# A change to a kernel

A Trainium2 kernel in raw Bass. Each change is traced through the code before it is run; then its result is given, and at the end why.

## The inputs

From the reference program:

~~~python
D_MODEL = 2048
BATCH = 1
SEQ = 256
DEPTH = 2
CHUNK = 64
QBLOCK = 128
N_MEM = 256
EPS = 1e-6
NEG = -1e30
FOX_HEADS = 8
FOX_HEAD_DIM = 128
FOX_WIDTH = FOX_HEADS * FOX_HEAD_DIM
MLA_HEADS = 8
MLA_NOPE = 128
MLA_ROPE = 64
MLA_V = 128
MLA_Q_RANK = 512
MLA_KV_RANK = 256
MLA_WIDTH = MLA_HEADS * MLA_V
ROPE_THETA = 10000.0
GLA_HEADS = 4
GLA_KEY_WIDTH = D_MODEL // 2
GLA_VAL_WIDTH = D_MODEL
GLA_DV = GLA_VAL_WIDTH // GLA_HEADS
GLA_GATE_RANK = 16
GLA_TAU = 16.0
MEM_HEADS = 4
MEM_HEAD_DIM = 128
MEM_WIDTH = MEM_HEADS * MEM_HEAD_DIM
EVEN_SIZES = (FOX_WIDTH, FOX_WIDTH, FOX_WIDTH, FOX_HEADS, FOX_WIDTH,
              MLA_Q_RANK, MLA_KV_RANK, MLA_ROPE, MLA_WIDTH,
              MEM_WIDTH, MEM_WIDTH)
ODD_SIZES = (GLA_KEY_WIDTH, GLA_KEY_WIDTH, GLA_VAL_WIDTH, GLA_GATE_RANK, GLA_VAL_WIDTH,
             MEM_WIDTH, MEM_WIDTH)
EVEN_IN = sum(EVEN_SIZES)
ODD_IN = sum(ODD_SIZES)
EVEN_MIX = FOX_WIDTH + MLA_WIDTH + MEM_WIDTH
N_EVEN = (DEPTH + 1) // 2
~~~

The reference program's inputs, by name, type and shape:

~~~text
x: float32 [1, 256, 2048]
mem: float32 [1, 256, 2048]
positions: int32 [1, 256]
e_norm_w: float32 [1, 2048]
e_w_in: float32 [1, 2048, 6984]
e_fox_b_f: float32 [1, 8]
e_mla_q_norm_w: float32 [1, 512]
e_mla_w_uq: float32 [1, 512, 1536]
e_mla_kv_norm_w: float32 [1, 256]
e_mla_w_ukv: float32 [1, 256, 2048]
e_mem_norm_w: float32 [1, 2048]
e_w_mem_kv: float32 [1, 2048, 1024]
e_w_out: float32 [1, 2560, 2048]
o_norm_w: float32 [1, 2048]
o_w_in: float32 [1, 2048, 7184]
o_gla_w_a2: float32 [1, 16, 1024]
o_gla_b_a: float32 [1, 1024]
o_gla_norm_w: float32 [1, 512]
o_mem_norm_w: float32 [1, 2048]
o_w_mem_kv: float32 [1, 2048, 1024]
o_w_out: float32 [1, 2560, 2048]
final_norm_w: float32 [2048]
~~~

## The kernel

This version passes the check below. Parts that the changes do not touch are left out, as marked.

~~~python
from contextlib import ExitStack
import numpy as np
import concourse.bass as bass
from concourse import mybir
F32 = mybir.dt.float32
F32R = mybir.dt.float32r
BF16 = mybir.dt.bfloat16
I32 = mybir.dt.int32
ALU = mybir.AluOpType
ACT = mybir.ActivationFunctionType
AX = mybir.AxisListType
P = 128
D = 2048
SEQ = 256
TT = SEQ // P
EPS = 1e-6
NEG = -1e30
FOX_H, MLA_H, MEM_H, GLA_H = 8, 8, 4, 4
HD = 128
ROPE = 64
QRANK, KVRANK = 512, 256
MLA_Q, MLA_KV = HD + ROPE, 2 * HD
GLA_DK, GLA_DV = 256, 512
GRANK = 16
TAU = 16.0
CHUNK = 64
MEMW = MEM_H * HD
# ... lines 28 to 33 stand in the diff
E_FF = 3 * FOXW
E_FG = E_FF + FOX_H
E_CQ = E_FG + FOXW
E_CKV = E_CQ + QRANK
# ... lines 38 to 40 left out
O_GA = 2 * GLA_H * GLA_DK + GLA_H * GLA_DV
O_GG = O_GA + GRANK
O_MQ = O_GG + GLA_H * GLA_DV
# ... lines 44 to 54 stand in the diff
def plan_streams():
    full = [2 * c for c in range(8)]
# ... lines 57 to 74 stand in the diff
        Stream("uq", "e_mla_w_uq", [0, 2], [16, 18], pan(0, 3), 0, tr("cq", [0, 2])),
# ... lines 76 to 88 stand in the diff
        x.chunk0, x.panel0 = chunk, panel
        chunk += x.kc * x.n
        panel += x.n
    return s
STREAMS = plan_streams()
AT = {s.name: s for s in STREAMS}
CHUNKS = STREAMS[-1].chunk0 + STREAMS[-1].kc * STREAMS[-1].n
GATES = ("fg", "memg_e", "mg", "gg", "memg_o")
HEADS = ([("fox", h, 0) for h in range(FOX_H)] + [("mem", h, 0) for h in range(MEM_H)]
         + [("mla", h, 0) for h in range(MLA_H)] + [("mem", h, 1) for h in range(MEM_H)])
V_MEM0, V_MLA, V_MEM1 = FOX_H, FOX_H + MEM_H, FOX_H + MEM_H + MLA_H
NH = len(HEADS)
NORMS = ["mem", "x_e", "cq", "ckv", "x_o"] + [f"gla{i}" for i in range(GLA_H * TT)] + ["final"]
def plan_schedule():
    at = []
    def put(n, step, *arg):
        at.append((n, len(at), step, arg))
    def transposes(stage, js, first, per=2):
        for i, j in enumerate(js):
            put(first + i // per, "T", stage, j)
    def head(v, n, b=1, d=3, e=4):
        put(n, "A", v)
        put(n + b, "B", v)
# ... lines 112 to 118 stand in the diff
    put(c, "sq", "x_e")
    for j in range(16):
        put(c + j // 2, "S", "x_e", j)
# ... lines 122 to 136 stand in the diff
    transposes("mix_e", range(16, 20), c + 5)
    put(c + 3, "kr")
# ... lines 139 to 144 left out
    for i in range(4):
        last = c + 4 * i + 3
        put(last + (i < 3), "sq", "x_o", i)
        if i < 3:
# ... lines 149 to 171 stand in the diff
def plan_banks():
    tp, sc = {}, {}
    def tp_use(*key):
        tp[key] = len(tp)
# ... lines 176 to 183 stand in the diff
                tp_use("Ar", *arg)
        elif step == "B":
# ... lines 186 to 188 left out
        elif step in ("G0", "G1"):
# ... lines 190 to 194 left out
TP, SC = plan_banks()
# ... lines 196 to 200 left out
PANEL_OF = {s.chunk0 + s.kc * (i + 1) - 1: (s, i) for s in STREAMS for i in range(s.n)}
def lin(a, coef, q):
# ... lines 203 to 213 stand in the diff
        top = (nc.sbuf_base + 63) // 64 * 64
        def region(nbytes):
            nonlocal top
            at = top
            top += (nbytes + 63) // 64 * 64
            return at
        def place(name, shape, dt=F32, at=None):
            if at is None:
                at = region(int(np.prod(shape[1:])) * (2 if dt == BF16 else 4))
            return nc.alloc_sbuf_tensor_at(name, shape, dt, offset=at)
        xres = place("xres", [P, TT, D])
# ... lines 225 to 250 left out
        proj_at = region(32 * KB)
        proj = place("proj", [P, TT, 4096], F32, proj_at)
        mem_t = place("mem_t", [P, D // P, SEQ], F32, proj_at)
        mem_rows = place("mem_rows", [P, TT, D], F32, proj_at + 16 * KB)
        x_t = place("x_t", [P, D // P, SEQ], F32, proj_at + 16 * KB)
        mk = [place(f"mk{i}", [P, TT, MEMW], F32, region_1 + (16 + 20 * i) * KB) for i in range(2)]
        gain_row = place("gain_row", [P, D], F32, proj_at)
        y = place("y", [P, TT, D], F32, proj_at + 8 * KB)
        mk_at, mv_at = [region(4 * KB) for _ in range(2)], [region(4 * KB) for _ in range(2)]
        mkt = [place(f"mkt{i}", [P, MEM_H, SEQ], F32, mk_at[i]) for i in range(2)]
        mv = [place(f"mv{i}", [P, TT, MEMW], F32, mv_at[i]) for i in range(2)]
# ... lines 262 to 268 stand in the diff
        c_pos = place("c_pos", [P, SEQ], F32R, c_at)
        c_neg = place("c_neg", [P, SEQ], F32R, c_at + KB)
        q_rot_t = [place(f"q_rot_t{i}", [P, SEQ], F32, c_at + KB * i) for i in range(2)]
# ... lines 272 to 287 stand in the diff
        pos_f = place("pos_f", [P, TT])
        ssq = place("ssq", [P, len(NORMS), TT, 4])
        rms = place("rms", [P, len(NORMS), TT])
        rms_half = place("rms_half", [P, len(NORMS), TT])
        ntmp = place("ntmp", [P, TT, 4])
# ... lines 293 to 300 stand in the diff
        fz, fa, fs, fp = (place(f"fox_{n}", [FOX_H, SEQ], F32, s0 + 12 * KB + KB * i) for i, n in enumerate("zasp"))
        t_ang, t_n = (place(f"trig_{n}", [P, TT, ROPE // 2], F32, s0 + 18 * KB + KB * i)
# ... lines 303 to 312 stand in the diff
        acc = [bank[0:2], bank[2:4]]
# ... lines 314 to 317 left out
        def sem(name):
# ... lines 319 to 325 stand in the diff
        hi_ready, lo_ready = sem("hi_ready"), sem("lo_ready")
        chunk_used = sem("chunk_used")
        acc_free = [sem(f"acc_free{i}") for i in range(2)]
        tanh_ready = sem("tanh_ready")
        tp_ready = sem("tp_ready")
        tp_free = [sem(f"tp_free{i}") for i in range(2)]
        t_hi_ready = sem("t_hi_ready")
# ... lines 333 to 335 left out
        consts_ready, masks_ready, sel_ready = sem("consts_ready"), sem("masks_ready"), sem("sel_ready")
        sq_ready, rms_ready = sem("sq_ready"), sem("rms_ready")
        angle_ready, trig_ready = sem("angle_ready"), sem("trig_ready")
        rope_k_ready, rope_q_ready = sem("rope_k_ready"), sem("rope_q_ready")
        fox_abs_ready, fox_exp_ready, c_ready = sem("fox_abs_ready"), sem("fox_exp_ready"), sem("c_ready")
        gla_log_ready, gla_cum_ready, gla_exp_ready = (
            sem("gla_log_ready"), sem("gla_cum_ready"), sem("gla_exp_ready"))
        gla_end_ready, gla_decay_ready = sem("gla_end_ready"), sem("gla_decay_ready")
# ... lines 344 to 350 stand in the diff
            def link(ins):
                count[0] += 1
                ins.then_inc(s, 1)
                eng.wait_ge(s, count[0])
# ... lines 355 to 357 left out
        def wait_evac(eng, name, i=None):
            s = AT[name]
            m = s.panel0 + (s.n - 1 if i is None else i)
            eng.wait_ge(acc_free[m % 2], 2 * (m // 2) + 2)
# ... lines 362 to 396 left out
        def values(v, k):
            kind, h, layer = HEADS[v]
# ... lines 399 to 406 left out
            return {"fox": MIX_FOX, "mla": MIX_MLA, "mem": MIX_MEM}[kind] + h * HD
# ... lines 408 to 419 stand in the diff
            if s.name in ("mem_e", "mem_o"):
                layer = int(s.name == "mem_o")
                if i == 1:
# ... lines 423 to 433 stand in the diff
        def run_streams(eng, chunk, side_work, lag):
            def side(s, i, c, q):
                back = c - lag
                if q is None:
                    side_work(s.chunk0 + i * s.kc + back, None)
# ... lines 439 to 445 stand in the diff
                            side(s, i, c, q)
                        chunk(s, i, c, q)
                        if not lag:
# ... lines 449 to 458 stand in the diff
                        i += 1
            for n in range(CHUNKS - lag, CHUNKS + 1):
                side_work(n, None)
        def chunk_no(s, i, c, q):
# ... lines 463 to 490 stand in the diff
                        sp.dma_start(mem_rows[:, t, :],
                                     t_in["mem"][0, t * P:(t + 1) * P, :]).then_inc(mem_rows_in, 16)
                if n == 13:
                    sp.wait_ge(sq_ready, 1)
                    sp.dma_start(x_t[:, :, :], t_in["x_t"].rearrange("(k p) m -> p k m", p=P)).then_inc(x_t_in, 16)
# ... lines 496 to 502 stand in the diff
                    sp.wait_ge(gla_out_ready, GLA_H * TT)
# ... lines 504 to 513 stand in the diff
            g = nc.gpsimd
# ... lines 515 to 519 left out
            g.memset(ones[:, :], 1.0).then_inc(consts_ready, 1)
# ... lines 521 to 557 left out
            norm(3, 1, KVRANK)
# ... lines 559 to 565 stand in the diff
                                  proj[:, t, kc:kc + H2], proj[:, t, kc + H2:kc + ROPE],
# ... lines 567 to 586 left out
            for i in range(GLA_H * TT):
# ... lines 588 to 590 left out
                g.tensor_tensor(rms[:, k + i, 0:1], ntmp[:, 0, 2:3], rms[:, 4, i % TT:i % TT + 1],
                                ALU.mult).then_inc(rms_ready, 1)
            norm(len(NORMS) - 1, 4, D)
        @block.scalar
# ... lines 595 to 609 stand in the diff
                if n >= RING:
                    act.wait_ge(chunk_used, chunk_no(s, i, c, q) - RING + 1)
                a.activation(slot(hi, s, i, c), slot(raw, s, i, c), ACT.Copy).then_inc(hi_ready, 1)
            def move_out(s, i, q):
                if s.name.startswith("out"):
                    return
                act.wait_ge(chunk_used, chunk_no(s, i, s.kc - 1, q) + 1)
# ... lines 617 to 661 left out
            def step_t(stage, j):
                u = TP["T", stage, j]
                act.wait_ge(tp_ready, u + 1)
                if stage == "mix_o" and j == 0:
                    act.wait_ge(sel_ready, 1)
                a.activation(act_hi[region_of(stage)][:, slot_of(stage, j), :], tp("T", stage, j)[:, 0:SEQ],
# ... lines 668 to 681 stand in the diff
                kind, h, _ = HEADS[v]
                scale = float((HD + ROPE) ** -0.5 if kind == "mla" else HD ** -0.5)
                if v >= 2:
                    act.wait_ge(score_ready, v - 1)
                act.wait_ge(tp_ready, TP["A", v] + 1)
# ... lines 687 to 693 left out
                if ("Ar", v) in TP:
# ... lines 695 to 697 left out
                    a.activation(q_rot_t[h // 2 % 2][:, :], tp("Ar", v)[:, 0:SEQ], ACT.Copy,
                                 scale=scale).then_inc(tp_free[TP["Ar", v] % 2], 1)
            def step_b(v):
# ... lines 701 to 704 left out
                elif v >= d:
                    act.wait_ge(tp_ready, TP["D", v - d] + 1)
                for t, c, n in spans(v):
# ... lines 708 to 716 stand in the diff
                if h:
# ... lines 718 to 731 left out
                a.activation(g_a[:, :], g_a[:, :], ACT.Exp, scale=1.0 / TAU).then_inc(gla_decay_ready, 1)
            def step_ge(h):
                u = TP["Ge", h]
                act.wait_ge(tp_ready, u + 1)
                a.activation(g_ke[:, :], tp("Ge", h)[:, 0:GLA_DK], ACT.Copy).then_inc(tp_free[u % 2], 1)
            def step_go(h, t):
                i = TT * h + t
                act.wait_ge(gla_out_ready, i + 1)
# ... lines 740 to 746 stand in the diff
                    move_out(*PANEL_OF[n], q)
# ... lines 748 to 751 left out
            for step, arg in BEFORE:
# ... lines 753 to 784 stand in the diff
                if n >= RING:
                    dve.wait_ge(chunk_used, chunk_no(s, i, c, q) - RING + 1)
                d.tensor_tensor(slot(lo, s, i, c), slot(raw, s, i, c), slot(hi, s, i, c).bitcast(F32),
                                ALU.subtract).then_inc(lo_ready, 1)
# ... lines 789 to 807 left out
                d.scalar_tensor_tensor(act_lo[r][:, at, :], tp("T", stage, j)[:, 0:SEQ], gain_of(stage, j),
                                       act_hi[r][:, at, :].bitcast(F32), ALU.mult,
                                       ALU.subtract).then_inc(tp_free[TP["T", stage, j] % 2], 1)
            def step_s(stage, j):
                r, src = int(stage == "mem_o"), x_t if stage == "x_e" else mem_t
# ... lines 813 to 816 left out
            def step_mk(layer, i):
                u = TP["mk", layer, i]
                dve.wait_ge(tp_ready, u + 1)
                d.tensor_copy(mkt[layer][:, 2 * i:2 * i + 2, :].rearrange("p h m -> p (h m)"),
                              tp("mk", layer, i)[:, :]).then_inc(tp_free[u % 2], 1)
            def step_kr():
                u = TP["kr",]
# ... lines 824 to 830 stand in the diff
                                ALU.add).then_inc(tp_free[u % 2], 1)
# ... lines 832 to 837 stand in the diff
                link(d.tensor_tensor(fs[:, :], fs[:, :], fa[:, :], ALU.mult))
                link(d.tensor_tensor(fa[:, :], fs[:, :], fs[:, :], ALU.mult))
                link(d.tensor_scalar(fp[:, :], fa[:, :], 1.0 / 17, None, ALU.mult))
# ... lines 841 to 846 stand in the diff
                link(d.tensor_tensor_scan(fp[:, :], fa[:, :], fz[:, :], 0.0, ALU.mult, ALU.add))
                dve.wait_ge(masks_ready, 1)
                link(d.tensor_copy(c_pos[:, :], c_zero[:, :]))
                link(d.tensor_copy(c_pos[0:FOX_H, :], fp[:, :]))
                link(d.tensor_tensor(c_pos[32:32 + FOX_H, :], fp[:, :], c_pos[0:FOX_H, :].bitcast(F32),
                                     ALU.subtract))
                link(d.tensor_scalar(c_neg[:, :], c_pos[:, :].bitcast(F32), -1.0, None, ALU.mult))
                d.tensor_copy(ident_b[:, :], ident[:, :])
                d.tensor_copy(sel[:, :], sel_f[:, :]).then_inc(c_ready, 1)
            def step_b(v):
                dve.wait_ge(score_ready, v + 1)
                for t, c, n in spans(v):
                    last = d.tensor_reduce(neg_max[:, v, t:t + 1], sc("B", v)[:, c:c + n], AX.X, ALU.max,
                                           negate=True)
# ... lines 861 to 866 left out
                d.tensor_copy(pt_of(v)[:, 0:n], tp("D", v)[:, 0:n]).then_inc(tp_free[u % 2], 1)
# ... lines 868 to 878 left out
                    last = d.scalar_tensor_tensor(g, sc("B", v)[:, t * P:(t + 1) * P], rinv[:, v, t:t + 1], g,
                                                  ALU.mult, ALU.mult)
# ... lines 881 to 884 left out
                d.tensor_copy(ga_t[:, :], tp("gaT")[0:GRANK, 0:SEQ]).then_inc(tp_free[u % 2], 1)
# ... lines 886 to 905 left out
                d.scalar_tensor_tensor(g_qd[:, :], tp("Gq", h)[:, :], float(GLA_DK ** -0.5), g_ep[:, :],
                                       ALU.mult, ALU.mult).then_inc(tp_free[u % 2], 1)
# ... lines 908 to 918 left out
                link(d.tensor_tensor(g_a[:, :], tp("Gk", h)[:, :], g_a[:, :], ALU.mult))
# ... lines 920 to 925 left out
                d.tensor_tensor(g_en[:, :], tp("Gk", h)[:, :], g_en[:, :], ALU.mult).then_inc(tp_free[u % 2], 1)
# ... lines 927 to 933 left out
                d.tensor_copy(g_att[0:CHUNK, :, CHUNK:P], b[0:CHUNK, :, CHUNK:P]).then_inc(sc_free[SC["Ga", h] % 2], 1)
# ... lines 935 to 939 left out
            def step_go(h, t):
                i = TT * h + t
                k = NORMS.index("gla0") + i
                dve.wait_ge(rms_ready, k + 1)
                g = gate[1][:, t, h * GLA_DV:(h + 1) * GLA_DV]
                d.scalar_tensor_tensor(g, sc("Go", h, t)[:, :], rms[:, k, 0:1], g, ALU.mult,
                                       ALU.mult).then_inc(sc_free[SC["Go", h, t] % 2], 1)
# ... lines 947 to 954 stand in the diff
                    move_out(*PANEL_OF[n], q)
# ... lines 956 to 959 left out
            for step, arg in BEFORE:
                if step in steps:
                    steps[step](*arg)
# ... lines 963 to 972 stand in the diff
            pe.wait_ge(consts_ready, 1)
            def tr(dst, src):
                return nc.tensor.transpose(dst, src, ident[:, :])
# ... lines 976 to 985 left out
            def project(s, i, c, q):
                w = s.cols[i][1]
                m = s.panel0 + i
                if c == 0 and m >= 2:
                    pe.wait_ge(acc_free[m % 2], lin(2 * (m // 2), 2, q))
                if i == 0 and s.ready and q is None:
                    for key in s.ready(c):
                        if key in S_INDEX:
                            pe.wait_ge(staged_lo, S_INDEX[key] + 1)
# ... lines 995 to 1003 stand in the diff
                        xl = act_lo[s.act][:, k, t * P:(t + 1) * P]
# ... lines 1005 to 1009 left out
            def step_t(stage, j):
# ... lines 1011 to 1030 left out
            def step_mk(layer, i):
                b = take_tp("mk", layer, i)
                wait_evac(pe, "mem_o" if layer else "mem_e", 0)
                for h in range(2):
                    for t in range(TT):
# ... lines 1036 to 1046 stand in the diff
                pe.wait_ge(rope_k_ready, 1)
                for z in range(2):
# ... lines 1049 to 1052 left out
            def step_a(v):
                kind, h, layer = HEADS[v]
# ... lines 1055 to 1109 left out
            def step_e(v):
                wait_tp_free(pe, "D", v)
                b, bl = sc("B", v), blocks(v)
                for i, (t, k) in enumerate(bl):
                    last = mm(b[:, t * P:(t + 1) * P], pt_of(v)[:, i * P:(i + 1) * P], values(v, k),
                              start=(k == 0), stop=(i + 1 == len(bl) or bl[i + 1][0] != t))
# ... lines 1116 to 1124 stand in the diff
                wait_tp_free(pe, "gaT")
                pe.wait_ge(wa2_in, 16)
                for kk in range(2):
                    c = h * GLA_DK + kk * P
                    last = mm(b[:, kk * SEQ:(kk + 1) * SEQ], wa2[:, c:c + P], ga_t[:, :], start=True, stop=True)
# ... lines 1130 to 1137 stand in the diff
                        last = tr(b[:, kk * SEQ + t * P:kk * SEQ + (t + 1) * P], proj[:, t, c:c + P])
# ... lines 1139 to 1145 left out
            def step_ga(h):
# ... lines 1147 to 1156 left out
                last.then_inc(gla_att_ready, 1)
# ... lines 1158 to 1163 stand in the diff
                wait_tp_free(pe, "Ge", h)
# ... lines 1165 to 1168 left out
            def step_g1(h):
# ... lines 1170 to 1173 left out
                for kk in range(2):
                    wait_tp_free(pe, "Gs", h, kk)
# ... lines 1176 to 1182 stand in the diff
                     "G0": step_g0, "G1": step_g1}
# ... lines 1184 to 1192 left out
WEIGHTS = ["x", "mem", "e_w_in", "e_fox_b_f", "e_mla_w_uq", "e_mla_w_ukv", "e_w_mem_kv", "e_w_out",
           "o_w_in", "o_gla_w_a2", "o_w_mem_kv", "o_w_out", "final_norm_w"]
def kernel(**inputs):
    import concourse.bacc as bacc
    from concourse.bass_utils import run_bass_kernel_spmd
    arrays = {name: np.ascontiguousarray(inputs[name]) for name in WEIGHTS}
    def columns(name):
        return np.asarray(inputs[name])[0].reshape(-1, P).T
    arrays["gains"] = np.ascontiguousarray(np.concatenate([columns(n) for n in (
        "e_norm_w", "o_norm_w", "e_mem_norm_w", "o_mem_norm_w", "e_mla_q_norm_w", "e_mla_kv_norm_w",
        "o_gla_norm_w", "o_gla_b_a")], axis=1))
# ... lines 1204 to 1213 stand in the diff
    t_in = {name: nc.dram_tensor(f"in_{name}", a.shape, mybir.dt.from_np(a.dtype), kind="ExternalInput").ap()
# ... lines 1215 to 1219 left out
~~~

## The check

Each version is built for the chip and then run in the instruction-level simulator with its race detector on. The run must end, and the outputs must be finite and agree with the reference within bounds. A version can fail by a data race, a semaphore race, a deadlock, NaN or inf, wrong values, a read of memory that it has not written, or a refusal by the build. The simulator fills memory that was never written with NaN and refuses most reads of bytes that still belong to an earlier tile.

## Change 1, to the kernel above

~~~diff
--- before.py
+++ after.py
@@ -28,6 +28,9 @@
 FOXW = FOX_H * HD
 MIX = 2560
 MIX_KT = MIX // P
+CKVW = KVRANK + ROPE + FOX_H
+MQGA = MEMW + GRANK
+MEM_T_CUT = (0, 2, 4, 8, 12, 16)
 RING = 4
 LAG = 4
 PW = 512
@@ -44,11 +47,13 @@
 O_MEMG = O_MQ + MEMW
 G_E, G_O, G_EM, G_OM, G_CQ, G_CKV, G_GLA, G_BA = 0, 16, 32, 48, 64, 68, 70, 74
 G_COLS = 82
+KR_AT = 3 * FOXW + QRANK + KVRANK
+FF_AT = KR_AT + ROPE
+KR_SCRATCH = FF_AT + FOX_H
 MIX_FOX, MIX_MLA, MIX_MEM = 0, FOXW, 2 * FOXW
 class Stream:
-    def __init__(self, name, w, ktiles, slots, cols, act, ready=None, per=2):
+    def __init__(self, name, w, ktiles, slots, cols, act, ready=None):
         self.name, self.w, self.ktiles, self.slots, self.cols = name, w, ktiles, slots, cols
-        self.per = per
         self.act, self.ready = act, ready
         self.kc = len(ktiles)
         self.n = len(cols)
@@ -57,18 +62,16 @@
     pan = lambda c0, n: [(c0 + PW * i, PW) for i in range(n)]
     def tr(stage, js):
         return lambda c: [(stage, js[c]), (stage, js[c] + 1)]
-    def all_of(stage):
-        return lambda c: [(stage, j) for j in range(16)]
     out1 = [0, 2, 4, 6, 16, 18]
     out2 = [8, 10, 12, 14]
+    first_o = [16, 18, 0, 2, 4, 6, 8, 10]
     s = [
         Stream("mem_e", "e_w_mem_kv", full, full, pan(0, 2), 0, tr("mem_e", full)),
         Stream("mem_o", "o_w_mem_kv", full, full, pan(0, 2), 1, tr("mem_o", full)),
         Stream("fox", "e_w_in", full, full, pan(0, 6), 0, tr("x_e", full)),
-        Stream("ff", "e_ff_w", [0], [0], [(0, FOX_H)], 0, per=16),
         Stream("fg", "e_w_in", full, full, pan(E_FG, 2), 0),
         Stream("cq", "e_w_in", full, full, pan(E_CQ, 1), 0),
-        Stream("ckv", "e_w_in", full, full, [(E_CKV, KVRANK + ROPE)], 0),
+        Stream("ckv", "e_ckv_ff", full, full, [(0, CKVW)], 0),
         Stream("mq_e", "e_w_in", full, full, pan(E_MQ, 1), 0),
         Stream("memg_e", "e_w_in", full, full, pan(E_MEMG, 1), 0),
         Stream("mg", "e_w_in", full, full, pan(E_MG, 2), 0),
@@ -76,13 +79,12 @@
         Stream("ukv", "e_mla_w_ukv", [0], [12], pan(0, 4), 0, tr("ckv", [0])),
         Stream("out1_e", "e_w_out", out1, out1, pan(0, 4), 0, tr("mix_e", out1)),
         Stream("out2_e", "e_w_out", out2, out2, pan(0, 4), 0, tr("mix_e", out2)),
-        Stream("ga", "o_ga_w", [0], [0], [(0, GRANK)], 1, all_of("x_o"), per=16),
+        Stream("mq_o", "o_mq_ga", full, full, [(0, MQGA // 2), (MQGA // 2, MQGA // 2)], 1, tr("x_o", full)),
+        Stream("memg_o", "o_w_in", full, full, pan(O_MEMG, 1), 1),
         Stream("gqkv", "o_w_in", full, full, pan(0, 8), 1),
         Stream("gg", "o_w_in", full, full, pan(O_GG, 4), 1),
-        Stream("mq_o", "o_w_in", full, full, pan(O_MQ, 1), 1),
-        Stream("memg_o", "o_w_in", full, full, pan(O_MEMG, 1), 1),
-        Stream("out1_o", "o_w_out", full, full, pan(0, 4), 1, tr("mix_o", full)),
-        Stream("out2_o", "o_w_out", [16, 18], [16, 18], pan(0, 4), 1, tr("mix_o", [16, 18])),
+        Stream("out1_o", "o_w_out", first_o, first_o, pan(0, 4), 1, tr("mix_o", first_o)),
+        Stream("out2_o", "o_w_out", [12, 14], [12, 14], pan(0, 4), 1, tr("mix_o", [12, 14])),
     ]
     chunk = panel = 0
     for x in s:
@@ -112,7 +114,7 @@
         put(n + d, "D", v)
         put(n + e, "E", v)
     for j in range(16):
-        put(j // 2 - LAG - 1, "S", "mem_e", j)
+        put(j // 2 - LAG - (j < 2), "S", "mem_e", j)
         put(4 + j // 2, "S", "mem_o", j)
     put(3, "sq", "mem")
     c = AT["mem_o"].chunk0
@@ -122,15 +124,17 @@
     for i in range(2):
         put(c + 3 + i, "mk", 0, i)
         put(c + 12 + i, "mk", 1, i)
-    c = AT["fg"].chunk0
-    put(c + 5, "ffT")
+    put(AT["fg"].chunk0 + 2, "trig")
     c = AT["ckv"].chunk0
     put(c + 1, "sq", "cq")
     transposes("cq", range(4), c + 2)
     c = AT["mq_e"].chunk0
     put(c + 1, "sq", "ckv")
-    for v in range(FOX_H + MEM_H):
-        head(v, c - 1 + (5 * v + 1) // 2)
+    for i in range(3):
+        put(c + (0, 1, 2)[i], "ff", i)
+    head(0, c + 1, b=2)
+    for v in range(1, FOX_H + MEM_H):
+        head(v, c + 1 + (5 * v + 1) // 2)
     c = AT["uq"].chunk0
     transposes("ckv", range(2), c, 1)
     transposes("mix_e", range(8), c + 1)
@@ -149,23 +153,22 @@
             transposes("x_o", range(4 * i, 4 * i + 4), last + 1)
     for j in range(12, 16):
         put(last, "T", "x_o", j)
+    c = AT["memg_o"].chunk0
+    put(c + 1, "gaT")
+    for i in range(MEM_H):
+        head(V_MEM1 + i, c + 5 + 3 * i)
     c = AT["gqkv"].chunk0
-    put(c + 1, "gaT")
-    c = AT["gg"].chunk0
     for h in range(GLA_H):
-        n = c + 11 * h
+        n = c + 56 + 10 * h
         put(n, "Gz", h)
         for i, step in enumerate(("Gq", "Gk", "Ge", "Ga", "G0", "G1")):
             put(n + 4 + i, step, h)
+    transposes("mix_o", range(16, 20), AT["gg"].chunk0 + 8)
     c = AT["out1_o"].chunk0
-    for j in range(4):
-        put(c - 1, "T", "mix_o", j)
-    transposes("mix_o", range(4, 16), c)
-    for i in range(MEM_H):
-        head(V_MEM1 + i, c + 1 + 4 * i)
-    transposes("mix_o", range(16, 20), AT["out2_o"].chunk0 - 4)
+    transposes("mix_o", range(16), c - 1)
     for i in range(4):
-        put(AT["out2_o"].chunk0 + 2 * i + 2, "sq", "final", i)
+        put(AT["out2_o"].chunk0 + 2 * i + 1, "y", i)
+        put(AT["out2_o"].chunk0 + 2 * i + 1, "sq", "final", i)
     at.sort()
     return [(n, step, arg) for n, _, step, arg in at]
 SCHEDULE = plan_schedule()
@@ -176,8 +179,10 @@
     def sc_use(*key):
         sc[key] = len(sc)
     for _, step, arg in SCHEDULE:
-        if step in ("T", "mk", "ffT", "kr", "gaT", "Gz", "Gq", "Gk", "Ge", "D"):
+        if step in ("T", "mk", "kr", "gaT", "Gz", "Gq", "Gk", "Ge", "D"):
             tp_use(step, *arg)
+        elif step == "ff" and arg[0] == 0:
+            tp_use("ffT")
         elif step == "A":
             tp_use(step, *arg)
             if HEADS[arg[0]][0] == "mla" and HEADS[arg[0]][1] % 2 == 0:
@@ -203,11 +208,14 @@
     return a if q is None else q * coef + a
 def looped(s):
     if s.n < 6 or s.kc % 2:
-        return 0
-    pairs = (s.n - 1) // 2
-    first = s.chunk0 + s.kc
+        return 0, 0
+    begin = 1 if s.n == 6 else 2
+    pairs = (s.n - 2) // 2
+    if begin == 2:
+        pairs -= 1
+    first = s.chunk0 + begin * s.kc
     assert not [n for n in AFTER if first - LAG <= n < first + pairs * 2 * s.kc], s.name
-    return pairs
+    return begin, pairs
 def build(nc, t_in, out):
     with ExitStack() as ctx:
         KB = 1024
@@ -262,7 +270,7 @@
         wa2 = place("wa2", [GRANK, GLA_H * GLA_DK], F32, mk_at[0])
         p1 = place("p1", [P, 2 * SEQ], F32, mv_at[0])
         pt1 = place("pt1", [P, 2 * SEQ], F32, mv_at[0] + 2 * KB)
-        mq = place("mq", [P, TT, MEMW])
+        mq = place("mq", [P, TT, MQGA])
         th_at = region(4 * KB)
         th = [place(f"tanh{i}", [P, PW], F32, th_at + 2 * KB * i) for i in range(TT)]
         c_at = region(2 * KB)
@@ -272,16 +280,17 @@
         qk1 = [place(f"qk1_{i}", [P, SEQ], F32, c_at + KB * i) for i in range(2)]
         junk = place("junk", [P, PW], BF16)
         ident = place("ident", [P, P])
-        ident_b = place("ident_b", [P, P], BF16)
-        fox_mask = place("fox_mask", [P, P], BF16)
-        mla_mask = place("mla_mask", [P, P], BF16)
+        layer_0_at = region(KB)
+        ident_b = place("ident_b", [P, P], BF16, layer_0_at)
+        fox_mask = place("fox_mask", [P, P], BF16, layer_0_at + KB // 4)
+        mla_mask = place("mla_mask", [P, P], BF16, layer_0_at + KB // 2)
+        cos = place("cos", [P, TT, ROPE // 2], F32, layer_0_at + 3 * KB // 4)
         gla_mask = place("gla_mask", [P, CHUNK])
         gains = place("gains", [P, G_COLS])
         half_gla = place("half_gla", [P, GLA_DV // P])
         sel_f = place("sel_f", [P, FOX_H])
         sel = place("sel", [P, FOX_H], F32R)
         fbias = place("fbias", [FOX_H, 1])
-        cos = place("cos", [P, TT, ROPE // 2])
         sin = place("sin", [P, TT, ROPE // 2])
         freq = place("freq", [P, ROPE // 2])
         pos_i = place("pos_i", [P, TT], I32)
@@ -293,8 +302,6 @@
         mhalf = place("mhalf", [P, TT])
         half_pi = place("half_pi", [P, 1])
         ones = place("ones", [P, 1])
-        ff = place("ff", [P, TT, FOX_H])
-        ga = place("ga", [P, TT, GRANK])
         neg_max = place("neg_max", [P, NH, TT])
         rsum = place("rsum", [P, NH, TT])
         rinv = place("rinv", [P, NH, TT])
@@ -303,10 +310,10 @@
                       for i, n in enumerate("an"))
         rope_a, rope_b = (place(f"rope_{n}", [P, MLA_H, ROPE // 2], F32, proj_at + 14 * KB + KB * i)
                           for i, n in enumerate("ab"))
-        kr_a, kr_b = (place(f"kr_{n}", [P, ROPE // 2], F32, proj_at + (4096 + 3904 + 64 * i) * 4)
+        kr_a, kr_b = (place(f"kr_{n}", [P, ROPE // 2], F32, proj_at + (4096 + KR_SCRATCH + 64 * i) * 4)
                       for i, n in enumerate("ab"))
         c_zero = place("c_zero", [P, SEQ], BF16, c_at + KB)
-        ga_t = place("ga_t", [GRANK, SEQ], F32, c_at)
+        ga_t = place("ga_t", [GRANK, SEQ], F32, layer_0_at)
         reset = place("reset", [P, 2 * SEQ], BF16, s1 + 19 * KB)
         assert top <= nc.sbuf_usable_end, (top, nc.sbuf_usable_end)
         bank = [ctx.enter_context(nc.psum_tensor(f"bank{i}", [P, PW], F32)) for i in range(8)]
@@ -319,7 +326,7 @@
             return ctx.enter_context(nc.semaphore(name))
         mem_rows_in, x_in, small_in, wa2_in, row_in, out_done = map(
             sem, ("mem_rows_in", "x_in", "small_in", "wa2_in", "row_in", "out_done"))
-        mem_t_in = [sem(f"mem_t_in{i}") for i in range(4)]
+        mem_t_in = [sem(f"mem_t_in{i}") for i in range(len(MEM_T_CUT) - 1)]
         x_t_in = sem("x_t_in")
         staged_hi, staged_lo = sem("staged_hi"), sem("staged_lo")
         raw_in = [sem(f"raw_in{i}") for i in range(RING)]
@@ -344,7 +351,8 @@
         gla_q_ready, gla_ops_ready, gla_att_ready = (
             sem("gla_q_ready"), sem("gla_ops_ready"), sem("gla_att_ready"))
         gla_out_ready = sem("gla_out_ready")
-        final_ready = sem("final_ready")
+        y_ready, left_ready, right_ready = sem("y_ready"), sem("left_ready"), sem("right_ready")
+        gains_in = sem("gains_in")
         act_step, dve_step, pool_step = sem("act_step"), sem("dve_step"), sem("pool_step")
         def linker(eng, s):
             count = [0]
@@ -408,12 +416,12 @@
         gate_panels = [(s, i) for s in STREAMS if s.name in GATES for i in range(s.n)]
         gate_index = {(s.name, i): k for k, (s, i) in enumerate(gate_panels)}
         def gate_dst(s, i):
-            layer = 0 if s.chunk0 < AT["ga"].chunk0 else 1
+            layer = 0 if s.chunk0 < AT["mq_o"].chunk0 else 1
             c = {"fg": MIX_FOX, "mg": MIX_MLA, "memg_e": MIX_MEM, "gg": 0, "memg_o": MIX_MEM}[s.name] + i * PW
             return gate[layer][:, :, c:c + PW]
         def norm_of(s):
             return NORMS.index({"e_w_mem_kv": "mem", "o_w_mem_kv": "mem", "e_w_in": "x_e", "o_w_in": "x_o",
-                                "e_ff_w": "x_e", "o_ga_w": "x_o",
+                                "e_ckv_ff": "x_e", "o_mq_ga": "x_o",
                                 "e_mla_w_uq": "cq", "e_mla_w_ukv": "ckv"}[s.w])
         def copy_dst(s, i, t, q):
             w = s.cols[0][1]
@@ -423,11 +431,7 @@
                     return mv[layer][:, t, :]
                 return mk[layer][:, t, :]
             if s.name in ("mq_e", "mq_o"):
-                return mq[:, t, :]
-            if s.name == "ff":
-                return ff[:, t, :]
-            if s.name == "ga":
-                return ga[:, t, :]
+                return mq[:, t, i * w:(i + 1) * w]
             base = {"fox": 0, "gqkv": 0, "uq": 0, "ukv": MLA_H * MLA_Q, "cq": 3 * FOXW,
                     "ckv": 3 * FOXW + QRANK}[s.name]
             return proj[:, t, bass.ds(lin(base + i * PW, 2 * PW, q), w)]
@@ -439,7 +443,7 @@
                 elif back in (-1, s.kc - 1):
                     side_work(s.chunk0 + i * s.kc + back, q)
             for s in STREAMS:
-                pairs = looped(s)
+                begin, pairs = looped(s)
                 def panel(i, q):
                     for c in range(s.kc):
                         if lag:
@@ -449,10 +453,10 @@
                             side(s, i, c, q)
                 i = 0
                 while i < s.n:
-                    if i == 1 and pairs:
+                    if i == begin and pairs:
                         with eng.Fori(0, pairs) as q:
-                            panel(1, q)
-                            panel(2, q)
+                            panel(begin, q)
+                            panel(begin + 1, q)
                         i += 2 * pairs
                     else:
                         panel(i, None)
@@ -463,28 +467,26 @@
             return lin(s.chunk0 + i * s.kc + c, 2 * s.kc, q)
         def slot(ring, s, i, c):
             n, w = s.chunk0 + i * s.kc + c, s.cols[i][1]
-            return ring[:, n % RING, 0:s.per * w].rearrange("p (k n) -> p k n", k=s.per)
+            return ring[:, n % RING, 0:2 * w].rearrange("p (k n) -> p k n", k=2)
         block = ctx.enter_context(nc.Block())
         @block.sync
         def _(sp):
             def load_mem_t(i):
-                sp.dma_start(mem_t[:, 4 * i:4 * i + 4, :],
-                             t_in["mem_t"][4 * P * i:4 * P * (i + 1), :].rearrange("(k p) m -> p k m", p=P)
+                k0, k1 = MEM_T_CUT[i], MEM_T_CUT[i + 1]
+                sp.dma_start(mem_t[:, k0:k1, :],
+                             t_in["mem_t"][P * k0:P * k1, :].rearrange("(k p) m -> p k m", p=P)
                              ).then_inc(mem_t_in[i], 16)
             def load(s, i, c, q):
                 n = s.chunk0 + i * s.kc + c
                 if n >= RING:
                     sp.wait_ge(lo_ready, chunk_no(s, i, c, q) - RING + 1)
                 c0, w = s.cols[i]
-                if s.per == 2:
-                    kt = s.ktiles[c]
-                    src = t_in[s.w][0, kt * P:(kt + 2) * P, bass.ds(lin(c0, 2 * PW, q), w)]
-                    src = src.rearrange("(k p) n -> p k n", p=P)
-                else:
-                    src = t_in[s.w]
+                kt = s.ktiles[c]
+                src = t_in[s.w][0, kt * P:(kt + 2) * P, bass.ds(lin(c0, 2 * PW, q), w)]
+                src = src.rearrange("(k p) n -> p k n", p=P)
                 sp.dma_start(slot(raw, s, i, c), src).then_inc(raw_in[n % RING], 16)
             def side_work(n, q):
-                if 0 <= n < 3:
+                if 0 <= n < len(MEM_T_CUT) - 2:
                     load_mem_t(n + 1)
                 if n == 4:
                     for t in range(TT):
@@ -496,7 +498,7 @@
                 if n == 17:
                     for t in range(TT):
                         sp.dma_start(xres[:, t, :], t_in["x"][0, t * P:(t + 1) * P, :]).then_inc(x_in, 16)
-                if n == AT["ga"].chunk0 - 4:
+                if n == AT["mq_o"].chunk0:
                     sp.wait_ge(score_ready, V_MLA)
                     sp.dma_start(wa2[:, :], t_in["o_gla_w_a2"][0]).then_inc(wa2_in, 16)
                 if n == AT["out2_o"].chunk0 - 8:
@@ -504,10 +506,13 @@
                     sp.dma_start(gain_row[:, :], t_in["final_norm_w"].partition_broadcast(P)).then_inc(row_in, 16)
             load_mem_t(0)
             run_streams(sp, load, side_work, 0)
+            half = D // 2
             for t in range(TT):
-                sp.wait_ge(final_ready, t + 1)
-                sp.dma_start(out[0, t * P:(t + 1) * P, :], y[:, t, :]).then_inc(out_done, 16)
-            sp.wait_ge(out_done, 16 * TT)
+                for i, ready in enumerate((left_ready, right_ready)):
+                    sp.wait_ge(ready, t + 1)
+                    sp.dma_start(out[0, t * P:(t + 1) * P, i * half:(i + 1) * half],
+                                 y[:, t, i * half:(i + 1) * half]).then_inc(out_done, 16)
+            sp.wait_ge(out_done, 16 * 2 * TT)
         @block.gpsimd
         def _(pool):
             link = linker(pool, pool_step)
@@ -559,7 +564,7 @@
             pool.wait_ge(trig_ready, 1)
             link(g.memset(k_rot[:, :, :, :, :], 0.0))
             wait_evac(pool, "ckv")
-            kc = 3 * FOXW + QRANK + KVRANK
+            kc = KR_AT
             for t in range(TT):
                 for z in range(2):
                     last = rotate(k_rot[:, t, z, z, 0:H2], k_rot[:, t, z, z, H2:ROPE],
@@ -595,15 +600,16 @@
         def _(act):
             link = linker(act, act_step)
             a = nc.scalar
-            a.dma_start(gains[:, :], t_in["gains"]).then_inc(small_in, 16)
+            a.dma_start(gains[:, :], t_in["gains"]).then_inc(gains_in, 16)
             a.dma_start(pos_i[:, :], t_in["pos"]).then_inc(small_in, 16)
             a.dma_start(freq[:, :], t_in["freq"]).then_inc(small_in, 16)
             a.dma_start(fbias[:, :], t_in["e_fox_b_f"].rearrange("a h -> h a")).then_inc(small_in, 16)
-            act.wait_ge(angle_ready, 1)
-            act.wait_ge(consts_ready, 1)
-            a.activation(sin[:, :, :], t_ang[:, :, :], ACT.Sin)
-            a.activation(cos[:, :, :], t_n[:, :, :], ACT.Sin, bias=half_pi[:, 0:1],
-                         scale=-1.0).then_inc(trig_ready, 1)
+            def step_trig():
+                act.wait_ge(angle_ready, 1)
+                act.wait_ge(consts_ready, 1)
+                a.activation(sin[:, :, :], t_ang[:, :, :], ACT.Sin)
+                a.activation(cos[:, :, :], t_n[:, :, :], ACT.Sin, bias=half_pi[:, 0:1],
+                             scale=-1.0).then_inc(trig_ready, 1)
             def split_hi(s, i, c, q):
                 n = s.chunk0 + i * s.kc + c
                 act.wait_ge(raw_in[n % RING], lin(16 * (n // RING + 1), 16 * 2 * s.kc // RING, q))
@@ -668,14 +674,15 @@
                              ACT.Copy, scale=gain_of(stage, j)).then_inc(t_hi_ready, 1)
             def step_s(stage, j):
                 if S_INDEX[stage, j] == 0:
-                    act.wait_ge(small_in, 16 * 4)
+                    act.wait_ge(gains_in, 16)
                 src = mem_t
                 if stage == "x_e":
                     act.wait_ge(chunk_used, AT["mem_o"].chunk0)
                     act.wait_ge(x_t_in, 16)
                     src = x_t
                 else:
-                    act.wait_ge(mem_t_in[j // 4], 16)
+                    piece = max(i for i, k in enumerate(MEM_T_CUT) if k <= j)
+                    act.wait_ge(mem_t_in[piece], 16)
                 a.activation(act_hi[int(stage == "mem_o")][:, j, :], src[:, j, :], ACT.Copy,
                              scale=gain_of(stage, j)).then_inc(staged_hi, 1)
             def step_a(v):
@@ -708,9 +715,10 @@
                     last = a.activation(p_of(v)[:, c:c + n], sc("B", v)[:, c:c + n], ACT.Exp,
                                         bias=neg_max[:, v, t:t + 1], accum_out=rsum[:, v, t:t + 1])
                 last.then_inc(exp_ready, 1)
-            def step_ff():
-                act.wait_ge(fox_abs_ready, 1)
-                a.activation(fs[:, :], fa[:, :], ACT.Exp, scale=-1.0).then_inc(fox_exp_ready, 1)
+            def step_ff(part):
+                if part == 0:
+                    act.wait_ge(fox_abs_ready, 1)
+                    a.activation(fs[:, :], fa[:, :], ACT.Exp, scale=-1.0).then_inc(fox_exp_ready, 1)
             def step_gz(h):
                 u = TP["Gz", h]
                 act.wait_ge(tp_ready, u + 1)
@@ -740,7 +748,7 @@
                 act.wait_ge(sq_ready, NORMS.index("gla0") + i)
                 a.activation(junk[:, :], sc("Go", h, t)[:, :], ACT.Square,
                              accum_out=ssq[:, NORMS.index("gla0") + i, 0, 0:1]).then_inc(sq_ready, 1)
-            steps = {"T": step_t, "S": step_s, "A": step_a, "B": step_b, "ffT": step_ff, "Gz": step_gz,
+            steps = {"T": step_t, "S": step_s, "A": step_a, "B": step_b, "ff": step_ff, "trig": step_trig, "Gz": step_gz,
                      "Ge": step_ge, "sq": squares, "G0": lambda h: step_go(h, 0), "G1": lambda h: step_go(h, 1)}
             def side_work(n, q):
                 if n in PANEL_OF:
@@ -753,32 +761,40 @@
                 if step in steps:
                     steps[step](*arg)
             run_streams(act, split_hi, side_work, LAG)
+            k = len(NORMS) - 1
+            act.wait_ge(rms_ready, k + 1)
+            act.wait_ge(y_ready, D // PW)
+            for t in range(TT):
+                a.activation(y[:, t, D // 2:D], y[:, t, D // 2:D], ACT.Copy,
+                             scale=rms[:, k, t:t + 1]).then_inc(right_ready, 1)
         @block.vector
         def _(dve):
             link = linker(dve, dve_step)
             d = nc.vector
-            dve.wait_ge(small_in, 16 * 4)
-            link(d.tensor_copy(pos_f[:, :], pos_i[:, :]))
-            for t in range(TT):
-                last = d.tensor_scalar(t_ang[:, t, :], freq[:, :], pos_f[:, t:t + 1], None, ALU.mult)
-            link(last)
-            link(d.tensor_scalar(t_n[:, :, :], t_ang[:, :, :], float(1 / (2 * np.pi)), None, ALU.mult))
-            magic = float(1.5 * 2 ** 23)
-            link(d.tensor_scalar(t_n[:, :, :], t_n[:, :, :], magic, magic, ALU.add, ALU.subtract))
-            rest, parts = 2 * np.pi, []
-            for i in range(5):
-                grid = 2.0 ** (-3 - 6 * i)
-                part = np.floor(rest / grid) * grid if i < 4 else rest
-                parts.append(float(part))
-                rest -= part
-            for part in parts:
-                link(d.scalar_tensor_tensor(t_ang[:, :, :], t_n[:, :, :], -part, t_ang[:, :, :],
-                                            ALU.mult, ALU.add))
-            top_angle = 3.1415925
-            link(d.tensor_scalar(t_ang[:, :, :], t_ang[:, :, :], top_angle, -top_angle, ALU.min, ALU.max))
-            d.scalar_tensor_tensor(t_n[:, :, :], t_ang[:, :, :], -1.0, t_ang[:, :, :], ALU.mult,
-                                   ALU.max).then_inc(angle_ready, 1)
-            d.tensor_scalar(half_gla[:, :], gains[:, G_GLA:G_GLA + 4], 0.5, None, ALU.mult).then_inc(sel_ready, 1)
+            def step_trig():
+                dve.wait_ge(small_in, 16 * 3)
+                dve.wait_ge(gains_in, 16)
+                link(d.tensor_copy(pos_f[:, :], pos_i[:, :]))
+                for t in range(TT):
+                    last = d.tensor_scalar(t_ang[:, t, :], freq[:, :], pos_f[:, t:t + 1], None, ALU.mult)
+                link(last)
+                link(d.tensor_scalar(t_n[:, :, :], t_ang[:, :, :], float(1 / (2 * np.pi)), None, ALU.mult))
+                magic = float(1.5 * 2 ** 23)
+                link(d.tensor_scalar(t_n[:, :, :], t_n[:, :, :], magic, magic, ALU.add, ALU.subtract))
+                rest, parts = 2 * np.pi, []
+                for i in range(5):
+                    grid = 2.0 ** (-3 - 6 * i)
+                    part = np.floor(rest / grid) * grid if i < 4 else rest
+                    parts.append(float(part))
+                    rest -= part
+                for part in parts:
+                    link(d.scalar_tensor_tensor(t_ang[:, :, :], t_n[:, :, :], -part, t_ang[:, :, :],
+                                                ALU.mult, ALU.add))
+                top_angle = 3.1415925
+                link(d.tensor_scalar(t_ang[:, :, :], t_ang[:, :, :], top_angle, -top_angle, ALU.min, ALU.max))
+                d.scalar_tensor_tensor(t_n[:, :, :], t_ang[:, :, :], -1.0, t_ang[:, :, :], ALU.mult,
+                                       ALU.max).then_inc(angle_ready, 1)
+                d.tensor_scalar(half_gla[:, :], gains[:, G_GLA:G_GLA + 4], 0.5, None, ALU.mult).then_inc(sel_ready, 1)
             def split_lo(s, i, c, q):
                 n = s.chunk0 + i * s.kc + c
                 dve.wait_ge(hi_ready, chunk_no(s, i, c, q) + 1)
@@ -824,7 +840,7 @@
                 dve.wait_ge(tp_ready, u + 1)
                 d.tensor_copy(k_rot_t[:, :, :].rearrange("p z m -> p (z m)"),
                               tp("kr")[:, :]).then_inc(tp_free[u % 2], 1)
-            def step_ff():
+            def ff_abs():
                 u = TP["ffT",]
                 dve.wait_ge(tp_ready, u + 1)
                 d.tensor_scalar(fz[:, :], tp("ffT")[0:FOX_H, 0:SEQ], fbias[:, 0:1], None,
@@ -832,6 +848,7 @@
                 dve.wait_ge(tp_free[u % 2], u // 2 + 1)
                 d.scalar_tensor_tensor(fa[:, :], fz[:, :], -1.0, fz[:, :], ALU.mult,
                                        ALU.max).then_inc(fox_abs_ready, 1)
+            def ff_series():
                 dve.wait_ge(fox_exp_ready, 1)
                 link(d.tensor_scalar(fa[:, :], fs[:, :], 2.0, None, ALU.add))
                 link(d.reciprocal(fa[:, :], fa[:, :]))
@@ -841,6 +858,7 @@
                 for odd in range(15, 1, -2):
                     link(d.scalar_tensor_tensor(fp[:, :], fp[:, :], 1.0 / odd, fa[:, :], ALU.add, ALU.mult))
                 link(d.scalar_tensor_tensor(fp[:, :], fp[:, :], 1.0, fs[:, :], ALU.add, ALU.mult))
+            def ff_sum():
                 link(d.tensor_scalar(fz[:, :], fz[:, :], 0.0, None, ALU.min))
                 link(d.scalar_tensor_tensor(fz[:, :], fp[:, :], -2.0, fz[:, :], ALU.mult, ALU.add))
                 link(d.memset(fa[:, :], 1.0))
@@ -947,8 +965,15 @@
             def step_g0(h):
                 step_state(h)
                 step_go(h, 0)
-            steps = {"T": step_t, "S": step_s, "mk": step_mk, "kr": step_kr, "ffT": step_ff, "B": step_b, "D": step_d,
-                     "E": step_e, "gaT": step_ga_t, "Gz": step_gz, "Gq": step_gq, "Gk": step_gk, "Ga": step_ga,
+            def step_y(i):
+                cols = slice(i * PW, (i + 1) * PW)
+                wait_evac(dve, "out2_o", i)
+                dve.wait_ge(row_in, 16)
+                for t in range(TT):
+                    last = d.tensor_tensor(y[:, t, cols], xres[:, t, cols], gain_row[:, cols], ALU.mult)
+                last.then_inc(y_ready, 1)
+            steps = {"T": step_t, "S": step_s, "mk": step_mk, "kr": step_kr, "B": step_b, "D": step_d,
+                     "ff": lambda i: (ff_abs, ff_series, ff_sum)[i](), "trig": step_trig, "y": step_y, "E": step_e, "gaT": step_ga_t, "Gz": step_gz, "Gq": step_gq, "Gk": step_gk, "Ga": step_ga,
                      "G0": step_g0, "G1": lambda h: step_go(h, 1)}
             def side_work(n, q):
                 if n in PANEL_OF:
@@ -963,10 +988,10 @@
             run_streams(dve, split_lo, side_work, LAG)
             k = len(NORMS) - 1
             dve.wait_ge(rms_ready, k + 1)
-            dve.wait_ge(row_in, 16)
+            dve.wait_ge(y_ready, D // PW)
             for t in range(TT):
-                d.scalar_tensor_tensor(y[:, t, :], xres[:, t, :], rms[:, k, t:t + 1], gain_row[:, :], ALU.mult,
-                                       ALU.mult).then_inc(final_ready, 1)
+                d.tensor_scalar(y[:, t, 0:D // 2], y[:, t, 0:D // 2], rms[:, k, t:t + 1], None,
+                                ALU.mult).then_inc(left_ready, 1)
         @block.tensor
         def _(pe):
             mm = nc.tensor.matmul
@@ -995,9 +1020,9 @@
                         else:
                             wait_tp_free(pe, "T", *key)
                 pe.wait_ge(lo_ready, chunk_no(s, i, c, q) + 1)
-                for j in range(s.per):
+                for j in range(2):
                     k = s.slots[c] + j
-                    first, end = (c == 0 and j == 0), (c == s.kc - 1 and j == s.per - 1)
+                    first, end = (c == 0 and j == 0), (c == s.kc - 1 and j == 2 - 1)
                     wh, wl = slot(hi, s, i, c)[:, j, :], slot(lo, s, i, c)[:, j, :]
                     for t in range(TT):
                         xh = act_hi[s.act][:, k, t * P:(t + 1) * P]
@@ -1036,11 +1061,13 @@
                         c = (2 * i + h) * HD
                         last = tr(b[:, h * SEQ + t * P:h * SEQ + (t + 1) * P], mk[layer][:, t, c:c + HD])
                 last.then_inc(tp_ready, 1)
-            def step_ff():
+            def step_ff(part):
+                if part:
+                    return
                 b = take_tp("ffT")
-                wait_evac(pe, "ff")
+                wait_evac(pe, "ckv")
                 for t in range(TT):
-                    last = tr(b[0:FOX_H, t * P:(t + 1) * P], ff[:, t, :])
+                    last = tr(b[0:FOX_H, t * P:(t + 1) * P], proj[:, t, FF_AT:FF_AT + FOX_H])
                 last.then_inc(tp_ready, 1)
             def step_kr():
                 b = take_tp("kr")
@@ -1116,9 +1143,9 @@
                 last.then_inc(out_ready, 1)
             def step_ga_t():
                 b = take_tp("gaT")
-                wait_evac(pe, "ga")
+                wait_evac(pe, "mq_o")
                 for t in range(TT):
-                    last = tr(b[0:GRANK, t * P:(t + 1) * P], ga[:, t, :])
+                    last = tr(b[0:GRANK, t * P:(t + 1) * P], mq[:, t, MEMW:MQGA])
                 last.then_inc(tp_ready, 1)
             def step_gz(h):
                 b = take_tp("Gz", h)
@@ -1130,8 +1157,8 @@
                 last.then_inc(tp_ready, 1)
             def step_gqk(step, h, base):
                 b = take_tp(step, h)
-                wait_evac(pe, "gqkv")
-                wait_evac(pe, "gqkv", 6)
+                wait_evac(pe, "gqkv", 2)
+                wait_evac(pe, "gqkv", 3)
                 for kk in range(2):
                     for t in range(TT):
                         c = base + h * GLA_DK + kk * P
@@ -1158,6 +1185,8 @@
             def step_g0(h):
                 at = 2 * GLA_H * GLA_DK + h * GLA_DV
                 b = take_sc("Go", h, 0)
+                wait_evac(pe, "gqkv", 6)
+                wait_evac(pe, "gqkv", 7)
                 pe.wait_ge(sc_free[SC["Ga", h] % 2], SC["Ga", h] // 2 + 1)
                 mm(b[:, :], g_att[:, 0, :], proj[:, 0, at:at + GLA_DV], start=True,
                    stop=True).then_inc(gla_out_ready, 1)
@@ -1176,7 +1205,7 @@
                     last = mm(b[:, :], g_qs[:, kk * P:(kk + 1) * P], g_st[:, kk, :], start=False,
                               stop=(kk == 1))
                 last.then_inc(gla_out_ready, 1)
-            steps = {"T": step_t, "mk": step_mk, "ffT": step_ff, "kr": step_kr, "A": step_a, "B": step_b,
+            steps = {"T": step_t, "mk": step_mk, "ff": step_ff, "kr": step_kr, "A": step_a, "B": step_b,
                      "D": step_d, "E": step_e, "gaT": step_ga_t, "Gz": step_gz,
                      "Gq": lambda h: step_gqk("Gq", h, 0),
                      "Gk": lambda h: step_gqk("Gk", h, GLA_H * GLA_DK), "Ge": step_ge, "Ga": step_ga,
@@ -1204,10 +1233,10 @@
     arrays["pos"] = np.ascontiguousarray(np.asarray(inputs["positions"]).reshape(TT, P).T)
     arrays["x_t"] = np.ascontiguousarray(arrays["x"][0].T)
     arrays["mem_t"] = np.ascontiguousarray(arrays["mem"][0].T)
-    def narrow(w, c, n):
-        return np.ascontiguousarray(w[0][:, c:c + n].reshape(D // P, P, n).transpose(1, 0, 2))
-    arrays["e_ff_w"] = narrow(arrays["e_w_in"], E_FF, FOX_H)
-    arrays["o_ga_w"] = narrow(arrays["o_w_in"], O_GA, GRANK)
+    def packed(name, *cols):
+        return np.ascontiguousarray(np.concatenate([arrays[name][:, :, c:c + n] for c, n in cols], axis=2))
+    arrays["e_ckv_ff"] = packed("e_w_in", (E_CKV, KVRANK + ROPE), (E_FF, FOX_H))
+    arrays["o_mq_ga"] = packed("o_w_in", (O_MQ, MEMW), (O_GA, GRANK))
     f = np.float32(1.0) / (np.float32(10000.0) ** (np.arange(0, ROPE, 2, dtype=np.float32) / np.float32(ROPE)))
     arrays["freq"] = np.ascontiguousarray(np.broadcast_to(f.astype(np.float32), (P, ROPE // 2)))
     nc = bacc.Bacc("TRN2", target_bir_lowering=False, num_devices=1)
~~~

### Trace

1. The hunks in order.
   - Constants: `CKVW` = 256+64+8 = 328, `MQGA` = 528, and `MEM_T_CUT` with five pieces.
   - Offsets: `KR_AT` = 3840, `FF_AT` = 3904, `KR_SCRATCH` = 3912. `Stream.per` is removed.
   - Streams: "ff" folds into "ckv" and "ga" into "mq_o". `mq_o` and `memg_o` now precede `gqkv` and `gg`. `out1_o` starts with slots 16 and 18.
   - Schedule: new places for trig, the ff parts, the heads, gaT, all GLA steps, the mix_o transposes and y.
   - `plan_banks`: "ffT" is taken once. `looped` now returns a begin and a pair count.
   - SBUF: `mq` widens. `ident_b`, both masks and `cos` move into one 1 KiB region that `ga_t` shares. `ff` and `ga` go.
   - Semaphores: `y_ready`, `left_ready`, `right_ready`, `gains_in`, and five `mem_t_in`.
   - `gate_dst`, `norm_of` and `copy_dst` follow the new streams. The SP load and the output DMA in halves change.
   - ACT and DVE: trig steps, split ff, y steps, and the final scale shared between them.
   - PE: sources for ffT and gaT, and evacuation waits for Gq, Gk and G0. The host packs two weights.

2. Packed widths. The ckv panel is written at base 3072+512 = 3584 and ends at 3584+328 = 3912. The rope columns start at 3584+256 = 3840 = `KR_AT`, and ff starts at 3904 = `FF_AT`. The scratch covers 3912..3943 and 3976..4007, inside 4096. For `mq_o`, panels of 264 land in `mq[:, t, 0:264]` and `[264:528]`; ga is 512..527. A slot uses 2·264 = 528 elements. PE waits `wait_evac(pe, "ckv")` and `wait_evac(pe, "mq_o")` before the transposes. These widths and writers agree.

3. Loops. For fox, n = 6: begin 1, pairs 2, panels 1 to 4. For gqkv, n = 8: begin 2, pairs 3-1 = 2, panels 2 to 5, then 6 and 7 static. With c as gqkv's first chunk, the guarded range is c+12..c+47. The layer-1 memory heads start at memg_o+5+3i, which for i = 3 is c+6, with E at c+10. GLA starts at c+56. Neither lies in the range. Each trip advances 16 chunks, so a ring semaphore gains 16·16/4 = 64, which is what `lin` uses. Panel m//2 advances one per trip.

4. Does `ga_t` overwrite live masks or `cos`? `ident_b`, `fox_mask`, `mla_mask` and `cos` take 256 bytes each, 1024 in all, exactly `ga_t`'s 256·4. DVE writes `ga_t` after `tp_ready` for gaT. PE raises that after the layer-0 heads, and the Trainium skill's TensorE page says matmuls complete in program order. Pool's rotations precede the layer-0 rope readiness that those PE steps depend on. The exact q-rotation waits are among the left-out lines; nothing printed contradicts the order.

5. Final stage. out2_o has kc = 2, so panel i ends at +2i+1, where DVE's `move_out` runs first and `step_y(i)` after. `wait_evac(dve, "out2_o", i)` and `row_in` guard the operands. The load of `gain_row` itself waits `gla_out_ready` for 8, so the proj bytes below `y` are finished with. ACT and DVE scale different halves after `y_ready` reaches 4. SP waits for t+1 on each half and for 64 on `out_done`. This closes.

6. Trig and gains. ACT's copies wait `gains_in` 16; DVE waits `small_in` 48 for the three remaining transfers. Pool waits `trig_ready` before the k rotation, and trig is scheduled at fg+2, before ckv. The scratch at s0+18 KiB may share bytes with tiles whose placement is left out.

7. GLA positions. `n = c + 56 + 10 * h`, with the six steps at n+4+i. So G0 is at c+64+10h and G1 at c+65+10h:
   - h=0: 64, 65
   - h=1: 74, 75
   - h=2: 84, 85
   - h=3: 94, 95

   gqkv is 8 panels of 8 chunks, so gg starts at c+64.

8. Are the gg gates written by then? `gate_dst` gives gg panel i columns i·512 of `gate[1]`. DVE's `side_work(n)` calls `move_out` when n is in `PANEL_OF`, that is at gg.chunk0+8i+7:
   - panel 0: c+71
   - panel 1: c+79
   - panel 2: c+87
   - panel 3: c+95

   DVE's `step_go` takes `g = gate[1][:, t, h * GLA_DV:(h + 1) * GLA_DV]` and multiplies in place. Head 0 runs at 64 and 65, before 71; head 1 at 74 and 75, before 79; head 2 at 84 and 85, before 87; head 3's G0 at 94, before 95. Only head 3's G1 at 95 follows its gate, since `move_out` is called before the `AFTER` steps.

9. Could a wait hold `step_go` until the gate is there? Its waits are `rms_ready` and the preceding chain. A wait could not help anyway, because the evacuation is a later instruction on DVE's own queue. PE's new waits in `step_g0` are for gqkv 6 and 7, at c+55 and c+63, and name no gg panel. In the old plan G0 was gg+8+11h against gate ends gg+7+8h, so every head came after its gate. The new plan reverses that.

10. What results? The product for seven of the eight (head, t) blocks is formed from whatever `gate[1]` held, and the gate evacuation then replaces the block. The body of `move_out` is left out, but in the old order it was the producer of the gate that `step_go` multiplied. The mix_o transposes for slots 0 to 15 start at c+95, so they read plain gates without the GLA output. These are finite, since the evacuation overwrites the earlier products. What the early read meets depends on the left-out placement of `gate`: stale finite data if the bytes are shared, NaN if never written.

11. Remaining places. Mix_o slots 16 to 19 are written at gg+8 and gg+9, while gg reads slots 0 to 15, so they do not collide. Memory heads finish their E at memg_o+9 or later, after memg_o's gate at +7. No cyclic wait appears: G0's gqkv panels are evacuated at c+63, ahead of c+64.

12. Forecast. The certain fault is the GLA multiply ahead of its gate, in queue order on every schedule. Wrong finite outputs are the most likely report. A refused or NaN read of `gate[1]` is the alternative if those bytes had no earlier writer. A race is less likely, since both accesses sit on DVE and the transposes follow both.

Verdict before the run: it gives wrong values (chance of passing: 7 in 100).

### Result

The version read memory that it had not written, or went out of bounds.

~~~text
RuntimeError: Attempt to read data for sbuf tensor gate1_58 (id: 15) accessed memory that's potentially conflicting with
  - act_hi0_53 (line 231, 
~~~

## Trying a fix

Step 8 found this: DVE's `step_go` multiplies `gate[1]` before gg's `move_out` writes it. The read tensor `gate1_58` (id 15) is that tile; `act_hi0_53`, line 231, is the conflicting owner, where the message is cut. Retiming heads covers every block and keeps the stream order.

~~~diff
--- before.py
+++ after.py
@@ -160,5 +160,5 @@
     c = AT["gqkv"].chunk0
     for h in range(GLA_H):
-        n = c + 56 + 10 * h
+        n = c + 63 + 9 * h
         put(n, "Gz", h)
         for i, step in enumerate(("Gq", "Gk", "Ge", "Ga", "G0", "G1")):
~~~

G0 moves to c+71, 80, 89, 98, against gate evacuations at c+71, 79, 87, 95, which come first on DVE. G1 follows one chunk later; the next Gz shares that chunk but sorts behind it. Head 3 ends at c+99, before its transposes at c+101. The new risk is head 3 interleaving with transposes of slots 0 to 9: likely safe, but their left-out waits could assume all heads done and deadlock. A hidden second fault also remains possible. Chance of passing: 66 in 100.

The patched version failed with a data race.

~~~text
RaceCondition: Single-core race (core 0)
READ(gate1_58) without proper synchronization with prior op WRITE(gate1_58) which is DVE instruction #642, but this READ is only synchronized with DVE instructions through #640.
Prior Instruction I-4719 : DVE TensorScalarPtr wait:S[tanh_ready]>=13 out=[dt.float32@gate1_58_set:[[5120, 128], [1, 512]]] in=[dt.float32@tanh0_95_set:[[512, 128], [1, 512]], 1, dt.float32@bank0_set:[[512, 128], [1, 512]]] op0=AluOpType.add reverse0=False op1=AluOpType.mult reverse1=False apply_transpose=False is_tensor_scalar_addr=False is_scalar_tensor_tensor=True is_tensor_tensor_scan=False negate_second_output=False  update:S[acc_free0]++1
[cut]
~~~

### A second try, on top of the first

The first fault is gone and another now shows. The prior op I-4719, DVE #642, is gg panel 0's evacuation at t=0: fg, memg_e, mg and memg_o take twelve `tanh_ready` counts, so this is the thirteenth. The read of `gate1_58` is cut, so its instruction is not named; it is likely `step_go` of head 0, which the retiming placed at c+71, right behind that evacuation. Queue order alone does not make a DVE read see a DVE write, and the read is synchronized only through #640. Head 0's read must be ordered after its panel's evacuation, and a wait for the panel's two `acc_free` increments gives that order. The wait belongs in DVE's `step_go`, where it covers all heads and both G0 and G1: head h reads columns h·512 to h·512+511, exactly gg panel h.

~~~diff
--- before.py
+++ after.py
@@ -960,4 +960,5 @@
                 k = NORMS.index("gla0") + i
                 dve.wait_ge(rms_ready, k + 1)
+                wait_evac(dve, "gg", h)
                 g = gate[1][:, t, h * GLA_DV:(h + 1) * GLA_DV]
                 d.scalar_tensor_tensor(g, sc("Go", h, t)[:, :], rms[:, k, 0:1], g, ALU.mult,
~~~

`wait_evac` names the two increments that panel h's evacuations raise, and both stand earlier on DVE's queue, at c+71, 79, 87 and 95, so the wait closes the race and cannot deadlock. Later increments of the same semaphore follow the wait on that queue. What remains is the tail: head 3 among the mix_o transposes, whose waits are left out, and the last stage's new halves, which may race unseen so far. Chance of passing: 72 in 100.

The patched version passed the check.

The pass confirms both patches together; the patched version was not run on a chip. The retiming orders gates before products; the wait in `step_go` supplies completion, which heads 1 to 3 likely had through `Ga`, placed behind their gates. Given up is GLA's start at c+56, eight chunks ahead of gg, for one at c+63, one chunk ahead, and its end before the transposes. The first forecast's "slots 0 to 9" is 0 to 7: G1 at c+99 sorts before 8 and 9. Its worry about their waits guessed at left-out lines.

## Why change 1 failed

The check's own rule decides the first fault: most reads of bytes that still belong to an earlier tile are refused, and this one was. Before the change, G0 stood at gg+8+11h, after each gate at gg+7+8h.

A chip would be harmed: by the code's order on DVE's own queue, `step_go` multiplies leftover activations, and the later gate evacuation likely replaces the product, its body being left out. Not run.

The second fault rests on the Trainium skill's page on VectorE perf modes: consecutive operations on that engine do not make a read after a write safe without a semaphore. That page also records that one intervening operation on the engine removed the stale read, and the panel's evacuation at t=1 likely stands between this write and this read. So a stale read on a chip is not shown here; the wait supplies the order that the check asks for. Before the change `Ga` at gg+7+11h came behind the gate, and PE's G0 waits for `sc_free` of `Ga`. The way through ACT's squares and Pool's `rms_ready` back to DVE then likely covered the evacuation too. After the first try, head 0's `Ga` at c+70 preceded its gate at c+71, so that chain ended before it. For heads 1 to 3 `Ga` stands at c+79, 88 and 97, behind the gates.

The trace in hindsight. Steps 7 to 9 found the fault, but steps 10 and 12 ranked the wrong outcome first. Step 10 wrote "stale finite data if the bytes are shared". The check as printed says it "refuses most reads of bytes that still belong to an earlier tile", and the unwritten case would meet NaN.

The only earlier writes into `gate[1]` are memg_o's gate and the layer-1 memory heads' updates of it, at columns from `MIX_MEM` = 2048, while head 0 reads columns 0 to 511. So neither placement of `gate1` led to a finite comparison. Step 12 kept the refusal as an alternative when it should have ranked it first.

Step 10 also says that the transposes of slots 0 to 15 read plain gates. By step 8's own count, head 3's G1 at c+95 follows its gate, so that one block would keep its product.

Step 12 held a race less likely "since both accesses sit on DVE". The first try's run shows that sharing DVE's queue does not rule one out; the patched version adds the wait.

To carry over. When a rescheduled step updates a buffer in place, compare its chunk, for every head, with the chunk of the step that writes the very bytes it reads; an earlier write to other columns of the buffer does not count. If it comes earlier, apply the checker's rule for unwritten or inherited bytes before predicting wrong values. If it comes later, still look for the semaphore that shows the write complete, even on the same engine.
